# A change to a kernel

A Trainium2 kernel in Tile. Each change is traced through the code before it is run; then its result is given, and at the end why.

## The inputs

From the reference program:

~~~python
D_MODEL = 1024
BATCH = 1
SEQ = 1024
DEPTH = 2
DEC_BATCH = 8
DEC_SEQ = 1
PAST_LEN = 8192
PAGE_SIZE = 128
N_EVEN = (DEPTH + 1) // 2
N_ODD = DEPTH // 2
EPS = 1e-6
A_WIDTH = D_MODEL
A_HEAD_DIM = 64
A_HEADS = A_WIDTH // A_HEAD_DIM
A_GROUPS = 2
A_STATE = 128
A_CONV = 4
A_CONV_DIM = A_WIDTH + 2 * A_GROUPS * A_STATE
SSD_CHUNK = 128
B_WIDTH = D_MODEL
B_CHUNK = 128
B_GROUPS = B_WIDTH // 128
C_WIDTH = D_MODEL
C_CONV = 31
D_WIDTH = D_MODEL
D_HEADS = 16
D_BLOCK = D_WIDTH // D_HEADS
D_CONV = 4
LRU_C = 8.0
EVEN_IN = 2 * A_WIDTH + 2 * A_GROUPS * A_STATE + A_HEADS + 3 * B_WIDTH
EVEN_MIX = A_WIDTH + B_WIDTH
EVEN_SPLITS = [A_WIDTH, A_WIDTH + A_CONV_DIM, A_WIDTH + A_CONV_DIM + A_HEADS,
               A_WIDTH + A_CONV_DIM + A_HEADS + B_WIDTH,
               A_WIDTH + A_CONV_DIM + A_HEADS + 2 * B_WIDTH]
ODD_IN = 3 * C_WIDTH + 2 * D_WIDTH
ODD_MIX = C_WIDTH + D_WIDTH
ODD_SPLITS = [C_WIDTH, 2 * C_WIDTH, 3 * C_WIDTH, 3 * C_WIDTH + D_WIDTH]
~~~

## The kernel

This version passes the check below. Parts that the changes do not touch are left out, as marked.

~~~python
from contextlib import ExitStack
import concourse.bass as bass
import concourse.tile as tile
from concourse import mybir
from concourse._compat import with_exitstack
from concourse.masks import make_identity
F32 = mybir.dt.float32
F32R = mybir.dt.float32r
AF = mybir.ActivationFunctionType
OP = mybir.AluOpType
P = 128
L = 1024
NS = 8
NT = L + NS
CH = NT // 3
NB = 8
NC = 8
EPS = 1e-6
WPRI = 700
NTAG = {"xy": 8, "bc": 4, "S": 1, "xx": 2, "ce": 1, "cb": 2, "ld": 2, "ws": 2, "mt": 4}
RELU_ACT = 4
CPRI = 4000
PROW = {}
# ... lines 24 to 27 left out
    PROW[_n] = _r
    _r += _k
PR_ALL = _r
PROW["bc_w"] = _r
PROW["bc_b"] = _r + 4
PR_BC = _r + 5
S_SSD, S_LRUC, S_LRU, S_BC = 0, 24, 48, 56
SR_ALL, SR_BC = 56, 80
@with_exitstack
def tile_trunk(ctx, tc, a, o):
    nc = tc.nc
    V, S, T, G, SY = nc.vector, nc.scalar, nc.tensor, nc.gpsimd, nc.sync
    cp = ctx.enter_context(tc.tile_pool(name="cp", bufs=1))
    wp = ctx.enter_context(tc.tile_pool(name="wp", bufs=2))
    hp = ctx.enter_context(tc.tile_pool(name="hp", bufs=1))
    sp = ctx.enter_context(tc.tile_pool(name="sp", bufs=2))
    pp = ctx.enter_context(tc.tile_pool(name="pp", bufs=1, space=bass.MemoryType.PSUM))
    dp = ctx.enter_context(tc.tile_pool(name="dp", bufs=1, space=bass.MemoryType.DRAM))
    def blk(tag, name, shape=None, dt=F32):
        return hp.tile(shape or [P, NT], dt, name=name, tag=tag, bufs=NTAG[tag])
    def bank(tag, name):
        return pp.tile([P, 512], F32, name=name, tag=tag, bufs=4 if tag == "mm" else 2)
    def dram(name, shape):
        return dp.tile(shape, F32, name=name, tag=name, bufs=1)
    def rowt(name):
        return sp.tile([38, P], F32, name=name, tag="rows", bufs=3)
    def rowb(src, off, n, parts=P):
        return bass.AP(tensor=src.tensor, offset=src.offset + off, ap=[[0, parts], [1, n]])
    def tok(c):
        return (P, c * P) if c < 8 else (NS, L)
    ident = cp.tile([P, P], F32, name="ident")
    make_identity(nc, ident)
    tri = cp.tile([P, P], F32, name="tri")
    one1 = cp.tile([P, 1], F32, name="one1")
# ... lines 62 to 65 left out
    epsc = cp.tile([P, 1], F32, name="epsc")
    V.memset(epsc, EPS)
    hnh = cp.tile([P, NB, NT], F32R, name="hnh")
    hnl = cp.tile([P, NB, NT], F32R, name="hnl")
    hn = [(hnh[:, k, :], hnl[:, k, :]) for k in range(NB)]
    def load_w(src, name):
        n = src.shape[1]
        with tc.high_priority(WPRI):
            raw = wp.tile([P, NB, n], F32, name="wr_" + name, tag="wr")
            SY.dma_start(raw, src.rearrange("(k p) c -> p k c", p=P))
            wh = wp.tile([P, NB, n], F32R, name="wh_" + name, tag="wh")
            S.copy(wh, raw)
            wl = wp.tile([P, NB, n], F32R, name="wl_" + name, tag="wl")
            V.tensor_sub(wl, raw, wh.bitcast(F32))
        return wh, wl
    def chunk(w, xs, c, name, evac, k0=0):
        wh, wl = w
        ps = bank("mm", f"mm_{name}_{c}")
        cs = slice(c * CH, (c + 1) * CH)
        for i in range(NB):
            k = (i + k0) % NB
            xh, xl = xs[k]
            T.matmul(ps[:, :CH], wh[:, k, :], xh[:, cs], start=i == 0, stop=False)
            T.matmul(ps[:, :CH], wh[:, k, :], xl[:, cs], start=False, stop=False)
            T.matmul(ps[:, :CH], wl[:, k, :], xh[:, cs], start=False, stop=i == NB - 1)
        evac(ps[:, :CH], cs)
    def unit(src, xs, name, evac, k0=0):
        w = load_w(src, name)
        for c in range(3):
            chunk(w, xs, c, name, evac, k0)
    def split(src, h, l):
        S.copy(h, src)
        V.tensor_sub(l, src, h.bitcast(F32))
    def act_evac(dst, func, **kw):
        def f(ps, cs):
            S.activation(dst[:, cs], ps, func, **kw)
        return f
    def copy_evac(dst):
        def f(ps, cs):
            S.copy(dst[:, cs], ps)
        return f
    def rstd_bcast(s, n, name):
        ps = bank("sA", "nst_" + name)
        for c in range(9):
            lo = c * P if c < 8 else NT - P
            T.matmul(ps[:, c:c + 1], s[:, lo:lo + P], one1, start=True, stop=True)
        st = sp.tile([P, 9], F32, name="st_" + name, tag="nst")
        S.activation(st, ps[:, :9], AF.Sqrt, bias=epsc, scale=1.0 / n)
        V.reciprocal(st, st)
        R = blk("mt", "R_" + name)
        for q in range(3):
            ps = bank("sA", f"nb_{name}{q}")
            for c in range(q * 4, min(9, q * 4 + 4)):
                i0 = 0 if c < 8 else P - NS
                T.matmul(ps[:, (c % 4) * P:(c % 4) * P + P - i0], st[:, c:c + 1].to_broadcast([P, P]), ident[:, i0:],
                         start=True, stop=True)
            n = 512 if q < 2 else NS
            S.copy(R[:, q * 512:q * 512 + n], ps[:, :n])
        return R
    x_p, x_s = a["x_prompt"][0], a["x_sample"].rearrange("b t d -> (b t) d")
    w_in_e, w_out_e = a["w_in_even"][0], a["w_out_even"][0]
    w_in_o, w_out_o = a["w_in_odd"][0], a["w_out_odd"][0]
    ZC, XC, DTC, UC, VC, GC = 0, 1024, 2560, 2576, 3600, 4624
    GAC, GBC, GCC, XDC, GDC = 0, 1024, 2048, 3072, 4096
    xts = []
    for c in range(9):
        n = P if c < 8 else NS
        xt = blk("xy" if c < 8 else "ws", f"xt{c}", [P, L])
        SY.dma_start(xt[:n], x_p[c * P:(c + 1) * P] if c < 8 else x_s)
        xts.append(xt)
    gb = blk("ws", "gb", [P, L])
    S.dma_start(gb, rowb(a["norm_even"], 0, L))
    for c in range(9):
        n = P if c < 8 else NS
        xt = xts[c]
        xn = blk("mt", f"xn{c}", [P, L])
        st = sp.tile([P, 1], F32, name=f"xst{c}", tag="xst")
# ... lines 143 to 155 left out
    pc = cp.tile([P, NB, PR_BC], F32, name="pc")
    sc = cp.tile([P, NB, SR_BC], F32, name="sc")
    def pcol(name, j, k=0):
        return pc[:, j, PROW[name] + k:PROW[name] + k + 1]
    def load_params():
        pr = blk("bc", "pr", [P, L])
        for name, r in PROW.items():
            if name in ("bc_w", "bc_b", "ssd_d", "ssd_a_log"):
                continue
            src = a[name]
            if name == "ssd_conv_w":
                S.dma_start(pr[r:r + 4], src[0, :, :L])
                S.dma_start(pr[PROW["bc_w"]:PROW["bc_w"] + 4, :512], src[0, :, L:])
            elif name == "ssd_conv_b":
                S.dma_start(pr[r:r + 1], src[:, :L])
                S.dma_start(pr[PROW["bc_b"]:PROW["bc_b"] + 1, :512], src[:, L:])
            elif len(src.shape) == 3:
                S.dma_start(pr[r:r + src.shape[1]], src[0])
            else:
                S.dma_start(pr[r:r + 1], src)
        hrow = sp.tile([2, 16], F32, name="hrow", bufs=1)
        S.dma_start(hrow[0:1], a["ssd_d"])
        S.dma_start(hrow[1:2], a["ssd_a_log"])
        hexp = blk("bc", "hexp", [2, 16, 64])
        V.tensor_copy(hexp, hrow[:, :, None].to_broadcast([2, 16, 64]))
        S.dma_start(pr[PROW["ssd_d"]:PROW["ssd_d"] + 2], hexp.rearrange("p h e -> p (h e)"))
        sr = blk("bc", "sr", [P, L])
        ssc = a["state_ssd_conv"][0].rearrange("b k c -> (b k) c")
        S.dma_start(sr[S_SSD:S_SSD + 24], ssc[:, :L])
        S.dma_start(sr[S_LRUC:S_LRUC + 24], a["state_lru_conv"][0].rearrange("b k c -> (b k) c"))
        S.dma_start(sr[S_LRU:S_LRU + 8], a["state_lru"][0])
        S.dma_start(sr[S_BC:S_BC + 24, :512], ssc[:, L:])
        for t, dst, rb, ra in ((pr, pc, PR_BC, PR_ALL), (sr, sc, SR_BC, SR_ALL)):
            for q in range(2):
                R = rb if q == 0 else ra
                ps = bank("sA", f"pct{rb}{q}")
                for i in range(4):
                    j = q * 4 + i
                    T.transpose(ps[:, i * P:i * P + R], t[:R, j * P:(j + 1) * P], ident[:R, :R])
                V.tensor_copy(dst[:, q * 4:q * 4 + 4, :R], ps.rearrange("p (i t) -> p i t", i=4)[:, :, :R])
    load_params()
    res0 = dram("res0", [NB, P, NT])
    def keep_x():
        for c in range(9):
            n = P if c < 8 else NS
            xo = blk("ld", f"xo{c}", [P, NB, P])
            for q in range(2):
                ps = bank("sB", f"xT{c}{q}")
                for i in range(4):
                    j = q * 4 + i
                    T.transpose(ps[:, i * P:i * P + n], xts[c][:n, j * P:(j + 1) * P], ident[:n, :n])
                S.copy(xo[:, q * 4:q * 4 + 4, :n], ps.rearrange("p (i t) -> p i t", i=4)[:, :, :n])
            SY.dma_start(res0[:, :, c * P:c * P + n].rearrange("j p t -> p j t"), xo[:, :, :n])
    def tail_rows(t, lo, n, name, *outs):
        ps = bank("sA", "tl_" + name)
        T.transpose(ps[:n, :P], t[:, lo:lo + n], ident)
        rows = rowt("rows_" + name)
        S.copy(rows[:n], ps[:n, :P])
        i = 0
        for dst in outs:
            m = dst.shape[0]
            SY.dma_start(dst, rows[i:i + m])
            i += m
    def conv4(rw, dst, w, bcol, srow, j):
        pw, pb = PROW[w], PROW[bcol]
        col = lambda k: pc[:, j, pw + k:pw + k + 1]
        S.activation(dst, rw, AF.Identity, bias=pc[:, j, pb:pb + 1], scale=col(3))
        for k in range(3):
            d = 3 - k
            V.scalar_tensor_tensor(dst[:, d:L], rw[:, :L - d], col(k), dst[:, d:L], op0=OP.mult, op1=OP.add)
        st = sc[:, j, srow:srow + 24].rearrange("p (b k) -> p k b", k=3)
        for k in range(3):
            V.scalar_tensor_tensor(dst[:, L:], st[:, k, :], col(k), dst[:, L:], op0=OP.mult, op1=OP.add)
    def x_post(rw, col, j, bc, dst, name):
        conv4(rw, dst, "bc_w" if bc else "ssd_conv_w", "bc_b" if bc else "ssd_conv_b", S_BC if bc else S_SSD, j)
        S.activation(dst, dst, AF.Silu)
        tail_rows(rw, L - 3, 11, name, o["ssd_conv_prompt"][0, 0, :, col:col + P], o["ssd_conv_sample"][0, :, 2, col:col + P])
    def x_unit(col, j, bc, dst, name):
        rw = blk("mt", f"rw_{name}")
        unit(w_in_e[:, XC + col:XC + col + P], hn, name, copy_evac(rw))
        x_post(rw, col, j, bc, dst, name)
    Bm, Cm, xy = [None, None], [None, None], [None] * 8
    bcs = dram("bcs", [4, NS, P])
    def b_unit(g):
        Bm[g] = blk("bc", f"B{g}")
        x_unit(1024 + g * P, g, True, Bm[g], f"B{g}")
    def c_unit(g):
        Cm[g] = blk("bc", f"C{g}")
        x_unit(1280 + g * P, 2 + g, True, Cm[g], f"C{g}")
    def bc_rows(g):
        ps = bank("sA", f"bcs{g}")
        T.transpose(ps[:NS, :P], Bm[g][:, L:], ident)
        T.transpose(ps[:NS, P:2 * P], Cm[g][:, L:], ident)
        for i in range(2):
            t = rowt(f"bcr{g}{i}")
            S.copy(t[:NS], ps[:NS, i * P:(i + 1) * P])
            SY.dma_start(bcs[2 * g + i], t[:NS])
    def xj(j):
        xy[j] = blk("xy", f"x{j}")
        x_unit(j * P, j, False, xy[j], f"x{j}")
    Bm[0], Cm[0] = blk("bc", "B0"), blk("bc", "C0")
    rws = [blk("mt", "rw_B0"), blk("mt", "rw_C0")]
    ws = [load_w(w_in_e[:, XC + 1024:XC + 1152], "B0"), load_w(w_in_e[:, XC + 1280:XC + 1408], "C0")]
    for c in range(3):
# ... lines 260 to 263 left out
    dt = cp.tile([P, 144], F32, name="dt")
    dA = cp.tile([P, 128], F32, name="dA")
    csv = cp.tile([P, 128], F32, name="csv")
    dec = cp.tile([P, 128], F32, name="dec")
    dtot = cp.tile([P, 128], F32, name="dtot")
    sel = cp.tile([32, 16], F32, name="sel")
    dtb = cp.tile([P, 16], F32, name="dtb")
    ea = cp.tile([P, 16], F32, name="ea")
    csd = dram("csd", [8, 16, P])
    def softplus(dst, t, n, name):
        tm = blk("ld", "spt_" + name, [P, 4, n])
        e, s, s2, p = (tm[:, i, :] for i in range(4))
        V.scalar_tensor_tensor(e, t, -1.0, t, op0=OP.mult, op1=OP.max)
        S.activation(e, e, AF.Exp, scale=-1.0)
        V.tensor_scalar(s, e, 2.0, None, op0=OP.add)
# ... lines 279 to 284 left out
        V.scalar_tensor_tensor(p, p, 1.0, s, op0=OP.add, op1=OP.mult)
        V.tensor_scalar(e, t, 0.0, None, op0=OP.max)
        V.scalar_tensor_tensor(dst, p, 2.0, e, op0=OP.mult, op1=OP.add)
    def dt_unit():
        draw = blk("mt", "draw", [32, NT])
        with tc.high_priority(WPRI):
            raw = wp.tile([P, NB, 16], F32, name="wr_dt", tag="wr")
            SY.dma_start(raw, w_in_e[:, DTC:DTC + 16].rearrange("(k p) c -> p k c", p=P))
            whl = wp.tile([P, NB, 32], F32R, name="wh_dt", tag="wh")
            S.copy(whl[:, :, :16], raw)
            V.tensor_sub(whl[:, :, 16:], raw, whl[:, :, :16].bitcast(F32))
        for c in range(3):
            ps = bank("mm", f"mm_dt{c}")
            cs = slice(c * CH, (c + 1) * CH)
            for k, (xh, xl) in enumerate(hn):
                T.matmul(ps[:32, :CH], whl[:, k, :], xh[:, cs], start=k == 0, stop=False)
                T.matmul(ps[:16, :CH], whl[:, k, :16], xl[:, cs], start=False, stop=k == NB - 1)
            S.copy(draw[:, cs], ps[:32, :CH])
        V.tensor_add(sel, ident[:32, :16], ident[:32, 16:32])
        S.dma_start(dtb, rowb(a["ssd_dt_bias"], 0, 16))
        S.dma_start(ea, rowb(a["ssd_a_log"], 0, 16))
        S.activation(ea, ea, AF.Exp)
        ps = bank("sA", "dtT")
        T.matmul(ps[:, 128:144], draw[:, :P], sel, start=True, stop=True)
        for c in range(9):
            n, lo = tok(c)
            T.matmul(ps[:n, c * 16:(c + 1) * 16], draw[:, lo:lo + n], sel, start=True, stop=True)
        dtr = blk("ld", "dtr", [P, 144])
        V.tensor_add(dtr.rearrange("p (c h) -> p c h", h=16), ps[:, :144].rearrange("p (c h) -> p c h", h=16),
                     dtb[:, None, :].to_broadcast([P, 9, 16]))
        softplus(dt, dtr, 144, "dt")
        V.scalar_tensor_tensor(dA.rearrange("p (c h) -> p c h", h=16), dt[:, :128].rearrange("p (c h) -> p c h", h=16),
                               -1.0, ea[:, None, :].to_broadcast([P, 8, 16]), op0=OP.mult, op1=OP.mult)
        ps = bank("sA", "cs")
        T.matmul(ps[:, :128], tri, dA, start=True, stop=True)
        T.matmul(ps[:, 128:256], ones, dA, start=True, stop=True)
        V.tensor_copy(csv, ps[:, :128])
        V.tensor_sub(dec, ps[:, 128:256], csv)
        S.activation(dec, dec, AF.Exp)
        S.activation(dtot, ps[:, 128:256], AF.Exp)
        csT = blk("ld", "csT", [16, 8, P])
        for q in range(2):
            ps = bank("sA", f"csT{q}")
            for i in range(4):
                c = q * 4 + i
                T.matmul(ps[:16, i * P:(i + 1) * P], dA[:, c * 16:(c + 1) * 16], tri, start=True, stop=True)
            S.copy(csT[:, q * 4:q * 4 + 4, :], ps[:16].rearrange("p (i t) -> p i t", i=4))
        SY.dma_start(csd.rearrange("c h l -> h c l"), csT)
    st2 = blk("S", "st2", [P, 2, 512])
    def ssd_group(g):
        h0 = g * 8
        st = st2[:, g, :]
        for c in range(NC):
# ... lines 338 to 351 left out
            bt = sp.tile([P, P], F32, name="bt" + tg, tag="bt")
            S.copy(bt, pb[:, :P])
            cbm = sp.tile([P, P], F32, name="cbm" + tg, tag="cbm")
# ... lines 355 to 378 left out
                V.scalar_tensor_tensor(xy[j][:, cs], xy[j][:, cs], pcol("ssd_d", j), py[:, i * P:(i + 1) * P],
                                       op0=OP.mult, op1=OP.add)
# ... lines 381 to 395 left out
    dtc = cp.tile([P, NB, NS], F32, name="dtc")
    dAc = cp.tile([P, NB, NS], F32, name="dAc")
    def sample_dt():
        ps = bank("sA", "dtc")
        dx = blk("ld", "dx", [NS, 16, 64])
        V.tensor_copy(dx, dt[:NS, 128:144, None].to_broadcast([NS, 16, 64]))
        dx = dx.rearrange("p h e -> p (h e)")
        for j in range(NB):
            T.matmul(ps[:, j * NS:(j + 1) * NS], dx[:, j * P:(j + 1) * P], ident[:NS, :NS], start=True, stop=True)
        V.tensor_copy(dtc, ps[:, :64].rearrange("p (j b) -> p j b", j=NB))
        eac = sp.tile([P, NB], F32, name="eac", bufs=1)
        S.activation(eac, pc[:, :, PROW["ssd_a_log"]], AF.Exp)
        V.scalar_tensor_tensor(dAc, dtc, -1.0, eac[:, :, None].to_broadcast([P, NB, NS]), op0=OP.mult, op1=OP.mult)
        S.activation(dAc, dAc, AF.Exp)
    def ssd_sample(g):
        bb = blk("xx", f"bb{g}", [P, NS, P])
        SY.dma_start(bb, rowb(bcs, 2 * g * NS * P, NS * P).rearrange("p (b n) -> p b n", b=NS))
        cb = blk("xx", f"cbb{g}", [P, NS, P])
        SY.dma_start(cb, rowb(bcs, (2 * g + 1) * NS * P, NS * P).rearrange("p (b n) -> p b n", b=NS))
        for i in range(4):
# ... lines 416 to 418 left out
            xd = sp.tile([P, 2, NS], F32, name=f"xds{j}", tag="xds")
# ... lines 420 to 427 left out
            V.scalar_tensor_tensor(xy[j][:, L:], xy[j][:, L:], pcol("ssd_d", j), xd[:, 1], op0=OP.mult, op1=OP.add)
# ... lines 429 to 432 left out
    mv = cp.tile([P, NB, 2], F32, name="mv")
    vsT = cp.tile([P, NB, NS], F32, name="vsT")
# ... lines 435 to 447 left out
        ps = bank("sA", f"vTs{j}")
# ... lines 449 to 452 left out
    def v_norm():
        for c in range(8):
            V.bn_aggr(mv[:, c, :], bst[:, c].rearrange("p j s -> p (j s)"))
        S.activation(mv[:, :, 1], mv[:, :, 1], AF.Sqrt, bias=epsc)
        V.reciprocal(mv[:, :, 1], mv[:, :, 1])
        vs = blk("mt", "vs", [NS, L])
        SY.dma_start(vs, vsd)
        b2 = sp.tile([NS, 2, 6], F32, name="vsb", bufs=1)
        for q in range(2):
            V.bn_stats(b2[:, q, :], vs[:, q * 512:(q + 1) * 512])
        m2 = sp.tile([NS, 2], F32, name="vsm", bufs=1)
        V.bn_aggr(m2, b2.rearrange("p q s -> p (q s)"))
        S.activation(m2[:, 1:2], m2[:, 1:2], AF.Sqrt, bias=epsc[:NS])
        V.reciprocal(m2[:, 1:2], m2[:, 1:2])
        V.tensor_scalar(vs, vs, m2[:, 0:1], m2[:, 1:2], op0=OP.subtract, op1=OP.mult)
        ps = bank("sA", "vsT")
        for j in range(8):
            T.transpose(ps[:, j * NS:(j + 1) * NS], vs[:, j * P:(j + 1) * P], ident[:NS, :NS])
        V.tensor_copy(vsT, ps[:, :64].rearrange("p (j b) -> p j b", j=NB))
        lgb = blk("mt", "lgb", [NS, L])
        S.dma_start(lgb, rowb(a["gmlp_ln_g"], 0, L, NS))
        V.tensor_mul(vs, lgb, vs)
        lbb = blk("mt", "lbb", [NS, L])
        S.dma_start(lbb, rowb(a["gmlp_ln_b"], 0, L, NS))
        V.tensor_add(vs, vs, lbb)
        SY.dma_start(o["gmlp_v_sample"].rearrange("a b t d -> (a b t) d"), vs)
    w00 = cp.tile([P, NB], F32, name="w00")
    gw = cp.tile([P, NB], F32, name="gw")
    mixw = {}
    def mix_weights():
        wsr = blk("ld", "wsr", [P, NB, P])
        S.dma_start(wsr, a["gmlp_w_s"][0].rearrange("g t s -> t g s"))
        wsT = blk("ws", "wsT", [P, NB, P])
        for q in range(2):
            ps = bank("sA", f"wsT{q}")
            for i in range(4):
                T.transpose(ps[:, i * P:(i + 1) * P], wsr[:, q * 4 + i, :], ident)
            V.tensor_mul(wsT[:, q * 4:q * 4 + 4, :], ps.rearrange("p (i t) -> p i t", i=4),
                         tri[:, None, :].to_broadcast([P, 4, P]))
        bsb = blk("ld", "bsb", [P, NB, P])
        S.dma_start(bsb, rowb(a["gmlp_b_s"], 0, L).rearrange("p (g t) -> p g t", g=NB))
        biasT = blk("ws", "biasT", [P, NB, P])
        for q in range(2):
            ps = bank("sA", f"rs{q}")
            T.matmul(ps, ones, wsT[:, q * 4:q * 4 + 4, :].rearrange("p g t -> p (g t)"), start=True, stop=True)
            for i in range(4):
                g = q * 4 + i
                V.scalar_tensor_tensor(biasT[:, g, :], ps[:, i * P:(i + 1) * P], pcol("gmlp_ln_b", g), bsb[:, g, :],
                                       op0=OP.mult, op1=OP.add)
        S.dma_start(w00, bass.AP(tensor=a["gmlp_w_s"].tensor, offset=a["gmlp_w_s"].offset, ap=[[0, P], [P * P, NB]]))
        V.tensor_mul(gw, w00, pc[:, :, PROW["gmlp_ln_g"]])
        mixw["w"], mixw["b"] = wsT, biasT
    mbd = dram("mbd", [NB, P, NT])
    def u_unit(g):
        u = blk("mt", f"u{g}")
        unit(w_in_e[:, UC + g * P:UC + (g + 1) * P], hn, f"u{g}", act_evac(u, AF.Gelu_apprx_tanh))
        vl = blk("ld", f"vl{g}", [P, NB, P])
        SY.dma_start(vl, vd[g])
        for c in range(8):
            V.tensor_scalar(vl[:, c, :], vl[:, c, :], mv[:, c, 0:1], mv[:, c, 1:2], op0=OP.subtract, op1=OP.mult)
        return u, vl
# ... lines 514 to 532 left out
    SY.dma_start(o["ssd_conv_sample"][0, :, 0:2, :], a["state_ssd_conv"][0, :, 1:3, :])
    sample_dt()
    bc_rows(0)
    def after(gens):
        while gens:
            try:
                next(gens[0])
                return
            except StopIteration:
                gens.pop(0)
    def run(seq, gens):
        for f, *args in seq:
            f(*args)
            after(gens)
# ... lines 547 to 556 left out
    for g in range(8):
# ... lines 558 to 563 left out
    def z_unit(j):
        t = blk("mt", f"sz{j}")
        unit(w_in_e[:, ZC + j * P:ZC + (j + 1) * P], hn, f"z{j}", act_evac(t, AF.Silu))
        V.tensor_mul(xy[j], xy[j], t)
        S.activation(t, xy[j], AF.Square)
        return t
    atags = (("bc", "xx"), ("bc", "xx"), ("bc", "ce"), ("bc", "ws"))
    dtags = (("mt", "xx"), ("mt", "xx"), ("mt", "ld"), ("mt", "ld"))
    def pair(tags, i, name):
        return blk(tags[i][0], "h_" + name, dt=F32R), blk(tags[i][1], "l_" + name, dt=F32R)
    def reload(src, dst, tag, name):
        t = blk(tag, name)
        SY.dma_start(t, src)
        split(t, *dst)
    mb, ma = [None] * 8, [None] * 8
    for g in range(2):
        acc = None
        for i in range(4):
# ... lines 582 to 586 left out
            if g == 1:
                mb[i] = pair(atags, i, f"mb{i}")
                reload(mbd[i], mb[i], "ld", f"mbl{i}")
        R = rstd_bcast(acc, 512, f"ga{g}")
        for i in range(4):
            j = g * 4 + i
            V.scalar_tensor_tensor(xy[j], xy[j], pcol("ssd_norm", j), R, op0=OP.mult, op1=OP.mult)
    for i in range(4):
        mb[4 + i] = hn[i]
        reload(mbd[4 + i], mb[4 + i], "ld", f"mbl{4 + i}")
        ma[4 + i] = hn[4 + i]
        split(xy[4 + i], *ma[4 + i])
    def out_pass(w, row0, mixes, res, name, dst, k0=0):
        for j in range(NB):
            r = blk("cb", f"r_{name}{j}")
            SY.dma_start(r, res[j])
            t = dst(j, r)
            def evac(ps, cs, t=t, r=r):
                V.tensor_add(t[:, cs], ps, r[:, cs])
            unit(w[row0:row0 + L, j * P:(j + 1) * P], mixes, f"{name}{j}", evac, k0)
            yield j, t
    res1, res2, res3 = (dram(f"res{i}", [NB, P, NT]) for i in (1, 2, 3))
    for j, t in out_pass(w_out_e, 1024, mb, res0, "ob", lambda j, r: r):
        SY.dma_start(res1[j], t)
    for i in range(4):
        ma[i] = pair(atags, i, f"ma{i}")
        split(xy[i], *ma[i])
    acc, xT2 = None, []
    for j, t in out_pass(w_out_e, 0, ma, res1, "oa", lambda j, r: blk("xy", f"x2_{j}"), 4):
        SY.dma_start(res2[j], t)
        xT2.append(t)
        sq = blk("mt", f"sq{j}")
        S.activation(sq, t, AF.Square)
        if acc is None:
            acc = sq
        else:
            V.tensor_add(acc, acc, sq)
    R = rstd_bcast(acc, 1024, "odd")
    for j in range(NB):
        V.scalar_tensor_tensor(xT2[j], xT2[j], pcol("norm_odd", j), R, op0=OP.mult, op1=OP.mult)
        split(xT2[j], *hn[j])
    ctok = dram("ctok", [NT, L])
    mdd = dram("mdd", [NB, P, NT])
    SY.dma_start(o["ccv_sample"][0, :, 0:29, :], a["state_ccv"][0, :, 1:30, :])
    SY.dma_start(o["lru_conv_sample"][0, :, 0:2, :], a["state_lru_conv"][0, :, 1:3, :])
    cvec = cp.tile([P, NB, 2], F32, name="cvec")
    nl = sp.tile([P, NB], F32, name="nl", bufs=1)
    V.tensor_scalar(nl, pc[:, :, PROW["lru_lambda"]], -1.0, None, op0=OP.mult)
    spl = sp.tile([P, NB], F32, name="spl", bufs=1)
# ... lines 636 to 639 left out
    for q, tag in enumerate(("S", "ws")):
        bd = blk(tag, f"bd{q}", [P, 2, 4, P])
        V.memset(bd, 0.0)
        for m, wn in enumerate(("lru_wa", "lru_wx")):
            for e in range(2):
                src = a[wn]
                for i in range(4):
                    S.dma_start(bd[e * 64:(e + 1) * 64, m, i, e * 64:(e + 1) * 64], src[0, 2 * (q * 4 + i) + e])
        bds.append(bd)
    def c_block(j):
        sb = blk("xy", f"gl{j}")
        unit(w_in_o[:, GBC + j * P:GBC + (j + 1) * P], hn, f"gb{j}", act_evac(sb, AF.Sigmoid))
        def evac(ps, cs):
            V.tensor_mul(sb[:, cs], ps, sb[:, cs])
        unit(w_in_o[:, GAC + j * P:GAC + (j + 1) * P], hn, f"ga{j}", evac)
        js = slice(j * P, (j + 1) * P)
        tail_rows(sb, L - 30, 38, f"cc{j}", o["ccv_prompt"][0, 0, :, js], o["ccv_sample"][0, :, 29, js])
        conv31(j, sb)
    def conv31(j, gl):
        w = lambda k: pcol("ccv_w", j, k)
        c = blk("bc", f"c{j}")
        S.activation(c, gl, AF.Identity, bias=pcol("ccv_b", j), scale=w(30))
        rows = blk("ce", f"ccs{j}", [120, 2, P])
        SY.dma_start(rows, a["state_ccv"][0, :, :, j * P:(j + 1) * P].rearrange("(i b) k c -> (b k) i c", i=2))
        ps = bank("sB", f"ccsT{j}")
        for i in range(2):
            T.transpose(ps[:, i * 120:(i + 1) * 120], rows[:, i, :], ident[:120, :120])
        pr_ = blk("ce", f"ccp{j}", [P, NS, 30])
        V.tensor_mul(pr_, ps[:, :240].rearrange("p (b k) -> p b k", k=30),
                     pc[:, j:j + 1, PROW["ccv_w"]:PROW["ccv_w"] + 30].to_broadcast([P, NS, 30]))
        rd = sp.tile([P, NS], F32, name=f"ccr{j}", tag="ccr")
        V.tensor_reduce(rd, pr_, axis=mybir.AxisListType.X, op=OP.add)
        V.tensor_add(c[:, L:], c[:, L:], rd)
        with tc.high_priority(-CPRI):
            for k in range(29, -1, -1):
                d = 30 - k
                V.scalar_tensor_tensor(c[:, d:L], gl[:, :L - d], w(k), c[:, d:L], op0=OP.mult, op1=OP.add)
        stg = blk("bc", f"cs{j}", [P, NB, P])
        for q in range(2):
            ps = bank("sB", f"cT{j}{q}")
            for i in range(4):
                T.transpose(ps[:, i * P:(i + 1) * P], c[:, (q * 4 + i) * P:(q * 4 + i + 1) * P], ident)
            S.copy(stg[:, q * 4:q * 4 + 4, :], ps.rearrange("p (i t) -> p i t", i=4))
        SY.dma_start(ctok[:L, j * P:(j + 1) * P].rearrange("(i p) c -> p i c", p=P), stg)
        ps = bank("sB", f"cTs{j}")
        T.transpose(ps[:NS, :P], c[:, L:], ident)
        r = blk("ce", f"css{j}", [NS, P])
        S.copy(r, ps[:NS, :P])
        SY.dma_start(ctok[L:, j * P:(j + 1) * P], r)
# ... lines 689 to 698 left out
        bd = bds[j // 4]
# ... lines 700 to 708 left out
        S.activation(av, r, AF.Exp, scale=cvec[:, j, 0:1])
        S.activation(r, r, AF.Tanh, scale=cvec[:, j, 1:2])
        hv = blk("mt", f"hv{j}")
        S.activation(hv, av, AF.Square)
        V.scalar_tensor_tensor(r, hv, 1.0, r, op0=OP.add, op1=OP.mult)
# ... lines 714 to 725 left out
    sgc, md, mc = [], [None] * 8, [None] * 8
# ... lines 727 to 734 left out
    for i in range(4):
        md[4 + i] = hn[i]
        reload(mdd[4 + i], md[4 + i], "cb", f"mdl{4 + i}")
    for j, t in out_pass(w_out_o, 1024, md, res2, "od", lambda j, r: r):
        SY.dma_start(res3[j], t)
    for q in range(3):
        cn = []
        for c in (range(q * 4, q * 4 + 4) if q < 2 else [8]):
# ... lines 743 to 745 left out
            b2 = sp.tile([P, 2, 6], F32, name=f"cb{c}", tag="cbst")
            for e in range(2):
                V.bn_stats(b2[:n, e, :], t[:n, e * 512:(e + 1) * 512])
            m2 = sp.tile([P, 2], F32, name=f"cm{c}", tag="cmv")
# ... lines 750 to 755 left out
        for j in range(8):
# ... lines 757 to 759 left out
            yc = blk("ce", f"yc{j}{q}", [P, 512])
            S.activation(yc[:, :n], ps[:, :n], AF.Silu, bias=pcol("ccv_ln_b", j), scale=pcol("ccv_ln_g", j))
            V.tensor_mul(sgc[j][:, q * 512:q * 512 + n], sgc[j][:, q * 512:q * 512 + n], yc[:, :n])
    for j in range(8):
        mc[j] = hn[4 + j] if j < 4 else pair(dtags, j - 4, f"mc{j}")
        split(sgc[j], *mc[j])
    fb = blk("ws", "fb", [P, L])
    S.dma_start(fb, rowb(a["final_norm"], 0, L))
    xT3 = [t for _, t in out_pass(w_out_o, 0, mc, res3, "oc", lambda j, r: blk("xy", f"x3_{j}"))]
    for c in range(9):
        n, lo = tok(c)
        y = blk("bc", f"y{c}", [P, L])
        st = sp.tile([P, 3], F32, name=f"fst{c}", tag="fst")
# ... lines 773 to 782 left out
        for q in range(2):
            qs = slice(q * 512, (q + 1) * 512)
            V.scalar_tensor_tensor(y[:n, qs], pss[q][:n], st[:n, 2:3], fb[:n, qs], op0=OP.mult, op1=OP.mult)
        SY.dma_start(o["y_prompt"][0, c * P:(c + 1) * P] if c < 8 else o["y_sample"].rearrange("b t d -> (b t) d"), y[:n])
_INS = ['x_prompt', 'x_sample', 'state_ssm', 'state_ssd_conv', 'state_ccv', 'state_lru_conv', 'state_lru',
        'norm_even', 'w_in_even', 'ssd_conv_w', 'ssd_conv_b', 'ssd_dt_bias', 'ssd_a_log', 'ssd_d', 'ssd_norm',
        'gmlp_ln_g', 'gmlp_ln_b', 'gmlp_w_s', 'gmlp_b_s', 'w_out_even',
        'norm_odd', 'w_in_odd', 'ccv_w', 'ccv_b', 'ccv_ln_g', 'ccv_ln_b',
        'lru_conv_w', 'lru_conv_b', 'lru_wa', 'lru_ba', 'lru_wx', 'lru_bx', 'lru_lambda', 'w_out_odd', 'final_norm']
_OUTS = [('y_prompt', (1, 1024, 1024)), ('y_sample', (8, 1, 1024)), ('ssm_prompt', (1, 1, 16, 64, 128)),
# ... lines 793 to 796 left out
def kernel(**inputs):
# ... lines 798 to 802 left out
    for name in _INS:
        v = np.ascontiguousarray(inputs[name])
        arrays[f"in_{name}_dram"] = v
        src = nc.dram_tensor(f"in_{name}_dram", v.shape, mybir.dt.from_np(v.dtype), kind="ExternalInput").ap()
        a[name] = src.rearrange("(o d) -> o d", o=1) if len(v.shape) == 1 else src
    for i, (name, shape) in enumerate(_OUTS):
        o[name] = nc.dram_tensor(f"out_{i}_dram", shape, F32, kind="ExternalOutput").ap()
# ... lines 810 to 814 left out
~~~

## The check

Each version is built for the chip and then run in the instruction-level simulator with its race detector on. The run must end, and the outputs must be finite and agree with the reference within bounds. A version can fail by a data race, a semaphore race, a deadlock, NaN or inf, wrong values, a read of memory that it has not written, or a refusal by the build. The simulator fills memory that was never written with NaN and refuses most reads of bytes that still belong to an earlier tile. Tile gives a tile its slot at its first write; tiles of one tag take their slots in the order in which the code first writes them, while other ready work may be reordered; a deadlock over slots is found when the kernel is built.

## Change 1, to the kernel above

~~~diff
--- before.py
+++ after.py
@@ -68,14 +68,17 @@
     hnh = cp.tile([P, NB, NT], F32R, name="hnh")
     hnl = cp.tile([P, NB, NT], F32R, name="hnl")
     hn = [(hnh[:, k, :], hnl[:, k, :]) for k in range(NB)]
-    def load_w(src, name):
-        n = src.shape[1]
-        with tc.high_priority(WPRI):
-            raw = wp.tile([P, NB, n], F32, name="wr_" + name, tag="wr")
+    def load_w(src, name, tags=None, pri=WPRI):
+        with tc.high_priority(pri):
+            raw = wp.tile([P, NB, P], F32, name="wr_" + name, tag="wr")
             SY.dma_start(raw, src.rearrange("(k p) c -> p k c", p=P))
-            wh = wp.tile([P, NB, n], F32R, name="wh_" + name, tag="wh")
+            if tags is None:
+                wh = wp.tile([P, NB, P], F32R, name="wh_" + name, tag="wh")
+                wl = wp.tile([P, NB, P], F32R, name="wl_" + name, tag="wl")
+            else:
+                wh = blk(tags[0], "wh_" + name, [P, NB, P], F32R)
+                wl = blk(tags[1], "wl_" + name, [P, NB, P], F32R)
             S.copy(wh, raw)
-            wl = wp.tile([P, NB, n], F32R, name="wl_" + name, tag="wl")
             V.tensor_sub(wl, raw, wh.bitcast(F32))
         return wh, wl
     def chunk(w, xs, c, name, evac, k0=0):
@@ -104,37 +107,46 @@
         def f(ps, cs):
             S.copy(dst[:, cs], ps)
         return f
-    def rstd_bcast(s, n, name):
+    def windows(lo, width):
+        out = []
+        for w in range(0, width, P):
+            m = min(P, width - w)
+            out.append((lo + w + m - P, P - m, w))
+        return out
+    def rstd_bcast(R, s, n, lo, width, name):
+        win = windows(lo, width)
         ps = bank("sA", "nst_" + name)
-        for c in range(9):
-            lo = c * P if c < 8 else NT - P
-            T.matmul(ps[:, c:c + 1], s[:, lo:lo + P], one1, start=True, stop=True)
-        st = sp.tile([P, 9], F32, name="st_" + name, tag="nst")
-        S.activation(st, ps[:, :9], AF.Sqrt, bias=epsc, scale=1.0 / n)
+        for i, (w0, _, _) in enumerate(win):
+            T.matmul(ps[:, i:i + 1], s[:, w0:w0 + P], one1, start=True, stop=True)
+        st = sp.tile([P, 9], F32, name="st_" + name, tag="nst")[:, :len(win)]
+        S.activation(st, ps[:, :len(win)], AF.Sqrt, bias=epsc, scale=1.0 / n)
         V.reciprocal(st, st)
-        R = blk("mt", "R_" + name)
-        for q in range(3):
+        for q in range(0, len(win), 4):
             ps = bank("sA", f"nb_{name}{q}")
-            for c in range(q * 4, min(9, q * 4 + 4)):
-                i0 = 0 if c < 8 else P - NS
-                T.matmul(ps[:, (c % 4) * P:(c % 4) * P + P - i0], st[:, c:c + 1].to_broadcast([P, P]), ident[:, i0:],
-                         start=True, stop=True)
-            n = 512 if q < 2 else NS
-            S.copy(R[:, q * 512:q * 512 + n], ps[:, :n])
+            end = 0
+            for i in range(q, min(len(win), q + 4)):
+                _, i0, w = win[i]
+                end = w + P - i0
+                T.matmul(ps[:, w - q * P:end - q * P], st[:, i:i + 1].to_broadcast([P, P]), ident[:, i0:], start=True, stop=True)
+            S.copy(R[:, lo + q * P:lo + end], ps[:, :end - q * P])
         return R
     x_p, x_s = a["x_prompt"][0], a["x_sample"].rearrange("b t d -> (b t) d")
     w_in_e, w_out_e = a["w_in_even"][0], a["w_out_even"][0]
     w_in_o, w_out_o = a["w_in_odd"][0], a["w_out_odd"][0]
     ZC, XC, DTC, UC, VC, GC = 0, 1024, 2560, 2576, 3600, 4624
     GAC, GBC, GCC, XDC, GDC = 0, 1024, 2048, 3072, 4096
-    xts = []
+    xts, ws = [], []
     for c in range(9):
         n = P if c < 8 else NS
         xt = blk("xy" if c < 8 else "ws", f"xt{c}", [P, L])
         SY.dma_start(xt[:n], x_p[c * P:(c + 1) * P] if c < 8 else x_s)
         xts.append(xt)
-    gb = blk("ws", "gb", [P, L])
-    S.dma_start(gb, rowb(a["norm_even"], 0, L))
+        if c == 0:
+            gb = blk("ws", "gb", [P, L])
+            SY.dma_start(gb, rowb(a["norm_even"], 0, L))
+        if c in (2, 3):
+            col = XC + 1024 + (c - 2) * 256
+            ws.append(load_w(w_in_e[:, col:col + P], "BC"[c - 2] + "0", None, 0))
     for c in range(9):
         n = P if c < 8 else NS
         xt = xts[c]
@@ -164,27 +176,27 @@
                 continue
             src = a[name]
             if name == "ssd_conv_w":
-                S.dma_start(pr[r:r + 4], src[0, :, :L])
-                S.dma_start(pr[PROW["bc_w"]:PROW["bc_w"] + 4, :512], src[0, :, L:])
+                SY.dma_start(pr[r:r + 4], src[0, :, :L])
+                SY.dma_start(pr[PROW["bc_w"]:PROW["bc_w"] + 4, :512], src[0, :, L:])
             elif name == "ssd_conv_b":
-                S.dma_start(pr[r:r + 1], src[:, :L])
-                S.dma_start(pr[PROW["bc_b"]:PROW["bc_b"] + 1, :512], src[:, L:])
+                SY.dma_start(pr[r:r + 1], src[:, :L])
+                SY.dma_start(pr[PROW["bc_b"]:PROW["bc_b"] + 1, :512], src[:, L:])
             elif len(src.shape) == 3:
-                S.dma_start(pr[r:r + src.shape[1]], src[0])
+                SY.dma_start(pr[r:r + src.shape[1]], src[0])
             else:
-                S.dma_start(pr[r:r + 1], src)
+                SY.dma_start(pr[r:r + 1], src)
         hrow = sp.tile([2, 16], F32, name="hrow", bufs=1)
-        S.dma_start(hrow[0:1], a["ssd_d"])
-        S.dma_start(hrow[1:2], a["ssd_a_log"])
+        SY.dma_start(hrow[0:1], a["ssd_d"])
+        SY.dma_start(hrow[1:2], a["ssd_a_log"])
         hexp = blk("bc", "hexp", [2, 16, 64])
         V.tensor_copy(hexp, hrow[:, :, None].to_broadcast([2, 16, 64]))
-        S.dma_start(pr[PROW["ssd_d"]:PROW["ssd_d"] + 2], hexp.rearrange("p h e -> p (h e)"))
+        SY.dma_start(pr[PROW["ssd_d"]:PROW["ssd_d"] + 2], hexp.rearrange("p h e -> p (h e)"))
         sr = blk("bc", "sr", [P, L])
         ssc = a["state_ssd_conv"][0].rearrange("b k c -> (b k) c")
-        S.dma_start(sr[S_SSD:S_SSD + 24], ssc[:, :L])
-        S.dma_start(sr[S_LRUC:S_LRUC + 24], a["state_lru_conv"][0].rearrange("b k c -> (b k) c"))
-        S.dma_start(sr[S_LRU:S_LRU + 8], a["state_lru"][0])
-        S.dma_start(sr[S_BC:S_BC + 24, :512], ssc[:, L:])
+        SY.dma_start(sr[S_SSD:S_SSD + 24], ssc[:, :L])
+        SY.dma_start(sr[S_LRUC:S_LRUC + 24], a["state_lru_conv"][0].rearrange("b k c -> (b k) c"))
+        SY.dma_start(sr[S_LRU:S_LRU + 8], a["state_lru"][0])
+        SY.dma_start(sr[S_BC:S_BC + 24, :512], ssc[:, L:])
         for t, dst, rb, ra in ((pr, pc, PR_BC, PR_ALL), (sr, sc, SR_BC, SR_ALL)):
             for q in range(2):
                 R = rb if q == 0 else ra
@@ -193,7 +205,6 @@
                     j = q * 4 + i
                     T.transpose(ps[:, i * P:i * P + R], t[:R, j * P:(j + 1) * P], ident[:R, :R])
                 V.tensor_copy(dst[:, q * 4:q * 4 + 4, :R], ps.rearrange("p (i t) -> p i t", i=4)[:, :, :R])
-    load_params()
     res0 = dram("res0", [NB, P, NT])
     def keep_x():
         for c in range(9):
@@ -253,9 +264,9 @@
     def xj(j):
         xy[j] = blk("xy", f"x{j}")
         x_unit(j * P, j, False, xy[j], f"x{j}")
+    load_params()
     Bm[0], Cm[0] = blk("bc", "B0"), blk("bc", "C0")
     rws = [blk("mt", "rw_B0"), blk("mt", "rw_C0")]
-    ws = [load_w(w_in_e[:, XC + 1024:XC + 1152], "B0"), load_w(w_in_e[:, XC + 1280:XC + 1408], "C0")]
     for c in range(3):
         for i in range(2):
             chunk(ws[i], hn, c, "BC"[i] + "0", copy_evac(rws[i]))
@@ -301,8 +312,8 @@
                 T.matmul(ps[:16, :CH], whl[:, k, :16], xl[:, cs], start=False, stop=k == NB - 1)
             S.copy(draw[:, cs], ps[:32, :CH])
         V.tensor_add(sel, ident[:32, :16], ident[:32, 16:32])
-        S.dma_start(dtb, rowb(a["ssd_dt_bias"], 0, 16))
-        S.dma_start(ea, rowb(a["ssd_a_log"], 0, 16))
+        SY.dma_start(dtb, rowb(a["ssd_dt_bias"], 0, 16))
+        SY.dma_start(ea, rowb(a["ssd_a_log"], 0, 16))
         S.activation(ea, ea, AF.Exp)
         ps = bank("sA", "dtT")
         T.matmul(ps[:, 128:144], draw[:, :P], sel, start=True, stop=True)
@@ -470,10 +481,10 @@
             T.transpose(ps[:, j * NS:(j + 1) * NS], vs[:, j * P:(j + 1) * P], ident[:NS, :NS])
         V.tensor_copy(vsT, ps[:, :64].rearrange("p (j b) -> p j b", j=NB))
         lgb = blk("mt", "lgb", [NS, L])
-        S.dma_start(lgb, rowb(a["gmlp_ln_g"], 0, L, NS))
+        SY.dma_start(lgb, rowb(a["gmlp_ln_g"], 0, L, NS))
         V.tensor_mul(vs, lgb, vs)
         lbb = blk("mt", "lbb", [NS, L])
-        S.dma_start(lbb, rowb(a["gmlp_ln_b"], 0, L, NS))
+        SY.dma_start(lbb, rowb(a["gmlp_ln_b"], 0, L, NS))
         V.tensor_add(vs, vs, lbb)
         SY.dma_start(o["gmlp_v_sample"].rearrange("a b t d -> (a b t) d"), vs)
     w00 = cp.tile([P, NB], F32, name="w00")
@@ -481,7 +492,7 @@
     mixw = {}
     def mix_weights():
         wsr = blk("ld", "wsr", [P, NB, P])
-        S.dma_start(wsr, a["gmlp_w_s"][0].rearrange("g t s -> t g s"))
+        SY.dma_start(wsr, a["gmlp_w_s"][0].rearrange("g t s -> t g s"))
         wsT = blk("ws", "wsT", [P, NB, P])
         for q in range(2):
             ps = bank("sA", f"wsT{q}")
@@ -490,7 +501,7 @@
             V.tensor_mul(wsT[:, q * 4:q * 4 + 4, :], ps.rearrange("p (i t) -> p i t", i=4),
                          tri[:, None, :].to_broadcast([P, 4, P]))
         bsb = blk("ld", "bsb", [P, NB, P])
-        S.dma_start(bsb, rowb(a["gmlp_b_s"], 0, L).rearrange("p (g t) -> p g t", g=NB))
+        SY.dma_start(bsb, rowb(a["gmlp_b_s"], 0, L).rearrange("p (g t) -> p g t", g=NB))
         biasT = blk("ws", "biasT", [P, NB, P])
         for q in range(2):
             ps = bank("sA", f"rs{q}")
@@ -499,7 +510,7 @@
                 g = q * 4 + i
                 V.scalar_tensor_tensor(biasT[:, g, :], ps[:, i * P:(i + 1) * P], pcol("gmlp_ln_b", g), bsb[:, g, :],
                                        op0=OP.mult, op1=OP.add)
-        S.dma_start(w00, bass.AP(tensor=a["gmlp_w_s"].tensor, offset=a["gmlp_w_s"].offset, ap=[[0, P], [P * P, NB]]))
+        SY.dma_start(w00, bass.AP(tensor=a["gmlp_w_s"].tensor, offset=a["gmlp_w_s"].offset, ap=[[0, P], [P * P, NB]]))
         V.tensor_mul(gw, w00, pc[:, :, PROW["gmlp_ln_g"]])
         mixw["w"], mixw["b"] = wsT, biasT
     mbd = dram("mbd", [NB, P, NT])
@@ -530,7 +541,6 @@
     dt_unit()
     for j in range(4):
         xj(j)
-    SY.dma_start(o["ssd_conv_sample"][0, :, 0:2, :], a["state_ssd_conv"][0, :, 1:3, :])
     sample_dt()
     bc_rows(0)
     def after(gens):
@@ -554,6 +564,9 @@
     run([(v_unit, 5), (v_unit, 6), (v_unit, 7)], gens)
     v_norm()
     mix_weights()
+    SY.dma_start(o["ssd_conv_sample"][0, :, 0:2, :], a["state_ssd_conv"][0, :, 1:3, :])
+    SY.dma_start(o["ccv_sample"][0, :, 0:29, :], a["state_ccv"][0, :, 1:30, :])
+    SY.dma_start(o["lru_conv_sample"][0, :, 0:2, :], a["state_lru_conv"][0, :, 1:3, :])
     for g in range(8):
         u, vl = u_unit(g)
         after(gens)
@@ -587,7 +600,7 @@
             if g == 1:
                 mb[i] = pair(atags, i, f"mb{i}")
                 reload(mbd[i], mb[i], "ld", f"mbl{i}")
-        R = rstd_bcast(acc, 512, f"ga{g}")
+        R = rstd_bcast(blk("mt", f"R{g}"), acc, 512, 0, NT, f"ga{g}")
         for i in range(4):
             j = g * 4 + i
             V.scalar_tensor_tensor(xy[j], xy[j], pcol("ssd_norm", j), R, op0=OP.mult, op1=OP.mult)
@@ -596,39 +609,68 @@
         reload(mbd[4 + i], mb[4 + i], "ld", f"mbl{4 + i}")
         ma[4 + i] = hn[4 + i]
         split(xy[4 + i], *ma[4 + i])
-    def out_pass(w, row0, mixes, res, name, dst, k0=0):
-        for j in range(NB):
-            r = blk("cb", f"r_{name}{j}")
-            SY.dma_start(r, res[j])
-            t = dst(j, r)
-            def evac(ps, cs, t=t, r=r):
-                V.tensor_add(t[:, cs], ps, r[:, cs])
-            unit(w[row0:row0 + L, j * P:(j + 1) * P], mixes, f"{name}{j}", evac, k0)
-            yield j, t
+    def out_pass(w, row0, mixes, res, name, dst, k0=0, extra=(), full=None, part=None):
+        nb = NB - (len(extra) + 2 if extra else 0)
+        def prep(j, tags=None, pri=WPRI):
+            wt = load_w(w[row0:row0 + L, j * P:(j + 1) * P], f"{name}{j}", tags, pri)
+            t = dst(j)
+            SY.dma_start(t, res[j])
+            def evac(ps, cs):
+                V.tensor_add(t[:, cs], ps, t[:, cs])
+            return wt, t, evac
+        for j in range(nb):
+            wt, t, evac = prep(j)
+            for c in range(3):
+                chunk(wt, mixes, c, f"{name}{j}", evac, k0)
+            full(j, t)
+        us = [prep(j, (None, None, *extra)[j - nb]) for j in range(nb, NB)]
+        for c in range(3) if us else ():
+            for i, (wt, t, evac) in enumerate(us):
+                chunk(wt, mixes, c, f"{name}{nb + i}", evac, k0)
+            part(c, [(nb + i, t) for i, (_, t, _) in enumerate(us)])
     res1, res2, res3 = (dram(f"res{i}", [NB, P, NT]) for i in (1, 2, 3))
-    for j, t in out_pass(w_out_e, 1024, mb, res0, "ob", lambda j, r: r):
-        SY.dma_start(res1[j], t)
+    def store_to(dst):
+        return lambda j, t: SY.dma_start(dst[j], t)
+    out_pass(w_out_e, 1024, mb, res0, "ob", lambda j: blk("cb", f"rb{j}"), full=store_to(res1))
     for i in range(4):
         ma[i] = pair(atags, i, f"ma{i}")
         split(xy[i], *ma[i])
-    acc, xT2 = None, []
-    for j, t in out_pass(w_out_e, 0, ma, res1, "oa", lambda j, r: blk("xy", f"x2_{j}"), 4):
+    xT2 = [None] * NB
+    nrm = {}
+    def xdst(j):
+        xT2[j] = blk("xy", f"x2_{j}")
+        return xT2[j]
+    def oa_full(j, t):
         SY.dma_start(res2[j], t)
-        xT2.append(t)
         sq = blk("mt", f"sq{j}")
         S.activation(sq, t, AF.Square)
-        if acc is None:
-            acc = sq
+        if j == 0:
+            nrm["acc"] = sq
         else:
-            V.tensor_add(acc, acc, sq)
-    R = rstd_bcast(acc, 1024, "odd")
-    for j in range(NB):
-        V.scalar_tensor_tensor(xT2[j], xT2[j], pcol("norm_odd", j), R, op0=OP.mult, op1=OP.mult)
-        split(xT2[j], *hn[j])
+            V.tensor_add(nrm["acc"], nrm["acc"], sq)
+    def oa_part(c, ts):
+        cs = slice(c * CH, (c + 1) * CH)
+        acc = nrm["acc"]
+        if c == 0:
+            nrm["sq"] = blk("mt", "sqp")
+        for i, (j, t) in enumerate(ts):
+            sq = nrm["sq"][:, (i + c) % 3 * CH:((i + c) % 3 + 1) * CH]
+            S.activation(sq, t[:, cs], AF.Square)
+            V.tensor_add(acc[:, cs], acc[:, cs], sq)
+            if c == 2:
+                SY.dma_start(res2[j], t)
+        if c == 0:
+            nrm["R"] = blk("mt", "Rodd")
+            nrm["tmp"] = blk("mt", "hntmp")
+        R, tmp = nrm["R"], nrm["tmp"]
+        rstd_bcast(R, acc, 1024, c * CH, CH, f"odd{c}")
+        for j in range(NB):
+            ts_ = slice((j % 3) * CH, (j % 3 + 1) * CH)
+            V.scalar_tensor_tensor(tmp[:, ts_], xT2[j][:, cs], pcol("norm_odd", j), R[:, cs], op0=OP.mult, op1=OP.mult)
+            split(tmp[:, ts_], hnh[:, j, cs], hnl[:, j, cs])
+    out_pass(w_out_e, 0, ma, res1, "oa", xdst, 4, (("ld", "ld"), ("S", "ws")), oa_full, oa_part)
     ctok = dram("ctok", [NT, L])
     mdd = dram("mdd", [NB, P, NT])
-    SY.dma_start(o["ccv_sample"][0, :, 0:29, :], a["state_ccv"][0, :, 1:30, :])
-    SY.dma_start(o["lru_conv_sample"][0, :, 0:2, :], a["state_lru_conv"][0, :, 1:3, :])
     cvec = cp.tile([P, NB, 2], F32, name="cvec")
     nl = sp.tile([P, NB], F32, name="nl", bufs=1)
     V.tensor_scalar(nl, pc[:, :, PROW["lru_lambda"]], -1.0, None, op0=OP.mult)
@@ -644,14 +686,24 @@
             for e in range(2):
                 src = a[wn]
                 for i in range(4):
-                    S.dma_start(bd[e * 64:(e + 1) * 64, m, i, e * 64:(e + 1) * 64], src[0, 2 * (q * 4 + i) + e])
+                    SY.dma_start(bd[e * 64:(e + 1) * 64, m, i, e * 64:(e + 1) * 64], src[0, 2 * (q * 4 + i) + e])
         bds.append(bd)
     def c_block(j):
         sb = blk("xy", f"gl{j}")
-        unit(w_in_o[:, GBC + j * P:GBC + (j + 1) * P], hn, f"gb{j}", act_evac(sb, AF.Sigmoid))
-        def evac(ps, cs):
+        wb = load_w(w_in_o[:, GBC + j * P:GBC + (j + 1) * P], f"gb{j}")
+        wa = load_w(w_in_o[:, GAC + j * P:GAC + (j + 1) * P], f"ga{j}")
+        eb = act_evac(sb, AF.Sigmoid)
+        def ea_(ps, cs):
             V.tensor_mul(sb[:, cs], ps, sb[:, cs])
-        unit(w_in_o[:, GAC + j * P:GAC + (j + 1) * P], hn, f"ga{j}", evac)
+        if j == 0:
+            for c in range(3):
+                chunk(wb, hn, c, f"gb{j}", eb)
+                chunk(wa, hn, c, f"ga{j}", ea_)
+        else:
+            for c in range(3):
+                chunk(wb, hn, c, f"gb{j}", eb)
+            for c in range(3):
+                chunk(wa, hn, c, f"ga{j}", ea_)
         js = slice(j * P, (j + 1) * P)
         tail_rows(sb, L - 30, 38, f"cc{j}", o["ccv_prompt"][0, 0, :, js], o["ccv_sample"][0, :, 29, js])
         conv31(j, sb)
@@ -735,8 +787,6 @@
     for i in range(4):
         md[4 + i] = hn[i]
         reload(mdd[4 + i], md[4 + i], "cb", f"mdl{4 + i}")
-    for j, t in out_pass(w_out_o, 1024, md, res2, "od", lambda j, r: r):
-        SY.dma_start(res3[j], t)
     for q in range(3):
         cn = []
         for c in (range(q * 4, q * 4 + 4) if q < 2 else [8]):
@@ -760,15 +810,22 @@
             yc = blk("ce", f"yc{j}{q}", [P, 512])
             S.activation(yc[:, :n], ps[:, :n], AF.Silu, bias=pcol("ccv_ln_b", j), scale=pcol("ccv_ln_g", j))
             V.tensor_mul(sgc[j][:, q * 512:q * 512 + n], sgc[j][:, q * 512:q * 512 + n], yc[:, :n])
-    for j in range(8):
-        mc[j] = hn[4 + j] if j < 4 else pair(dtags, j - 4, f"mc{j}")
+    for j in range(4):
+        mc[j] = hn[4 + j]
+        split(sgc[j], *mc[j])
+    out_pass(w_out_o, 1024, md, res2, "od", lambda j: blk("cb", f"rd{j}"), full=store_to(res3))
+    for j in range(4, 8):
+        mc[j] = pair(dtags, j - 4, f"mc{j}")
         split(sgc[j], *mc[j])
     fb = blk("ws", "fb", [P, L])
-    S.dma_start(fb, rowb(a["final_norm"], 0, L))
-    xT3 = [t for _, t in out_pass(w_out_o, 0, mc, res3, "oc", lambda j, r: blk("xy", f"x3_{j}"))]
-    for c in range(9):
+    SY.dma_start(fb, rowb(a["final_norm"], 0, L))
+    xT3 = [None] * NB
+    def x3dst(j):
+        xT3[j] = blk("xy", f"x3_{j}")
+        return xT3[j]
+    def final_tok(c):
         n, lo = tok(c)
-        y = blk("bc", f"y{c}", [P, L])
+        y = blk(("ce", "S", "ws")[c % 3], f"y{c}", [P, L])
         st = sp.tile([P, 3], F32, name=f"fst{c}", tag="fst")
         pss = []
         for q in range(2):
@@ -784,6 +841,10 @@
             qs = slice(q * 512, (q + 1) * 512)
             V.scalar_tensor_tensor(y[:n, qs], pss[q][:n], st[:n, 2:3], fb[:n, qs], op0=OP.mult, op1=OP.mult)
         SY.dma_start(o["y_prompt"][0, c * P:(c + 1) * P] if c < 8 else o["y_sample"].rearrange("b t d -> (b t) d"), y[:n])
+    def oc_part(c, ts):
+        for t in ((0, 1), (2, 3, 4), (5, 6, 7, 8))[c]:
+            final_tok(t)
+    out_pass(w_out_o, 0, mc, res3, "oc", x3dst, 0, (("bc", "bc"), ("bc", "bc")), lambda j, t: None, oc_part)
 _INS = ['x_prompt', 'x_sample', 'state_ssm', 'state_ssd_conv', 'state_ccv', 'state_lru_conv', 'state_lru',
         'norm_even', 'w_in_even', 'ssd_conv_w', 'ssd_conv_b', 'ssd_dt_bias', 'ssd_a_log', 'ssd_d', 'ssd_norm',
         'gmlp_ln_g', 'gmlp_ln_b', 'gmlp_w_s', 'gmlp_b_s', 'w_out_even',
~~~

### Trace

1. The diff in order.
- `load_w`: fixed shape `[P, NB, P]`; optional `tags` through `blk`, and `pri`.
- `windows` and `rstd_bcast`: column ranges, caller's R, sA banks.
- Input loop: `gb` (ws) before `xt8`; B0/C0 weights loaded at c = 2, 3.
- Many `S.dma_start` become `SY.dma_start`. `load_params()` moves below the helper definitions. The old `ws = [...]` goes.
- Three state-to-output DMAs move to after `mix_weights`.
- The gated norm passes its own R (mt).
- `out_pass`: in-place residual; last four blocks interleaved with `extra` tags. `oa_part` normalises per chunk into hnh/hnl.
- `c_block`: both weights loaded first; j = 0 interleaves.
- The `od` pass moves behind the q loop; `mc[0..3]` is split before it, `mc[4..7]` after.
- Final tokens use ce/S/ws and run inside `oc_part`.

2. `load_w`. Every visible caller slices 128 columns; `dt_unit` has its own 16-column load, so the fixed n fits. `v_unit` is partly left out. `wh` is written by `S.copy(wh, raw)` before `wh.bitcast(F32)` is read. The extra tiles are 4096 bytes in tags that already hold `[P, NT]` (4128) or `[P, L]` tiles, so no tag grows visibly. `pri=0` is a value between the positive and negative ones already given to `high_priority`.

3. `windows(0, 1032)`: w = 0 gives (0, 0, 0), w = 512 gives (512, 0, 512), and the last, w = 1024 with m = 8, gives (904, 120, 1024). At q = 8 the output is `ps[:, 0:8]` and the copy goes to R[1024:1032]. This equals the old code. `windows(344, 344)` gives (344,0,0), (472,0,128), (560,40,256). The last output is columns 256:344, 88 wide, from `ident[:, 40:]`. Output t takes st row 40 + t, which is token 560 + 40 + t = 600 + t, and R gets 344 + 256 + t = 600 + t. For c = 0 the last window begins at 216, for c = 2 at 904; both stay in their own chunk. Does a window read an acc column not yet summed? No: 560..687 lies inside 344..687. Each matmul has `start=True, stop=True` in disjoint columns, so cleared bits harm nothing, as the Trainium skill's PSUM page says of groups that do not accumulate. 344 columns fit one bank.

4. Input loop. ws has 2 slots: `gb`, then `xt8`. Both were live together before too. `col` is XC+1024 at c = 2 and XC+1280 at c = 3, the old columns. wh and wl have 2 slots each, taken by B0 and C0 until their three chunks end; the next weights come later in code. The chunk loop reads `ws[i]`, now filled earlier.

5. `load_params()` runs before `Bm[0], Cm[0]`, so the bc order is still pr, hexp, sr, B0, C0. Only definitions and the `res0`/`bcs` allocations stand between the old and new place. `pc` and `sc` are first read visibly after it. The rows written to `pr` are the same. The `SY` queue carries plain copies with no cast or accumulate, which the DMA page permits from SP. Issue order gives no completion order, but Tile derives the waits from the tiles, the `hexp` to `pr` copy included.

6. The moved output copies touch `ccv_sample` rows 0..28 while `tail_rows` writes row 29; `lru_conv_sample` and `ssd_conv_sample` rows 0..1 likewise stand beside row 2. The bytes are disjoint.

7. `out_pass` without extra: nb = 8, `us` is empty, and the loop iterates over `()`. In ob, `t` is in cb (2 slots); `SY.dma_start(t, res[j])` writes it before `V.tensor_add(t[:, cs], ps, t[:, cs])`. The add has one PSUM input and exact in-place overlap. `evac` closes over the locals of its own `prep` call, so the lost default arguments do not matter.

8. oa: extra has 2 entries, so nb = 8 - 4 = 4 and `us` holds j = 4..7 with tags None, None, (ld, ld), (S, ws). wh/wl: 2 slots, j = 4 and 5. ld: 2 slots, both for j = 6; the `mbl` reloads are finished. S: 1 slot; st2's use is the earlier SSD stage. ws: 2 slots, `l_ma3` and `wl_oa7`; `l_mb3` ended with ob. Do `bd0` (S) and `bd1` (ws) collide? They are first written later in code and wait for releases that do not depend on them. wr rotates, since a raw tile is released after its split.

9. mt in oa, 4 slots: sq0 (acc), sq1, sq2, sq3, then sqp, Rodd, hntmp. sq1..3 each end with their add. Live at the peak: acc, sqp, Rodd, hntmp, exactly four. No fifth is needed before c = 2 ends.

10. Does `oa_part` overwrite an operand still needed? `ma[4 + i] = hn[4 + i]`, and part c writes `hnh[:, j, cs]` for all j. At c = 0 it writes columns 0..343 of blocks 4..7. All matmuls on those columns, for j = 0..3 over all chunks and j = 4..7 at c = 0, precede it; the c = 1 matmuls read 344..687. At c = 2 it writes 688..1031 after the last readers. Tile orders those write-after-read pairs. Normalised values go to `tmp`, so `xT2` stays unnormalised for `res2[j]`, stored at c == 2 after its last evacuation. acc over cs has j = 0..3 whole and 4..7 added before `rstd_bcast`. The values hold.

11. `c_block` holds two wh and two wl tiles, exactly the slots. In each chunk the sigmoid writes `sb[:, cs]` before the multiply reads it. xy slots of x2_j are free once part 2 ends.

12. Could the moved `od` pass hold slots that the q loop needs? md[0..3] and the `cn` tiles are allocated in left-out lines. md[4..7] is hn[0..3]. The reload goes through cb rather than ld, which fits md pairs in dtags: mt 4, xx 2, ld 2, all held until od. The q loop visibly needs ce for `yc`; dtags has no ce. If `cn` sat in mt, four tiles would wait for md, whose last reader comes later: a deadlock only if that reader depended on the `cn` tiles. The printed lines do not show that tag, so this remains a risk and not a finding.

13. `mc[0..3]` = hn[4..7] is split before od, which reads hn[0..3]; no overlap. `mc[4..7]` takes mt, xx, ld after od, the last reader of md. sgc is read by its splits before x3_j takes its xy slots.

14. oc: j = 6, 7 need four bc tiles, all 4 slots. The final y tiles left bc, which makes room. y tags: ce y0, y3, y6; S y1, y4, y7; ws y2, y5, y8 beside fb. bd0 and bd1 ended with `d_block`. Each y is released by its own DMA.

15. Token coverage: part 0 has 344 columns ready and runs tokens to 255; part 1 has 688 and runs to 639; part 2 runs 640..1031. `final_tok` reads only finished columns of all eight xT3.

16. Weighing. No printed line gives a fault. The riskiest new access is the hn write beneath a live `ma` in `oa_part`, closed by `cs = slice(c * CH, (c + 1) * CH)` together with the chunk-outer order. The remaining danger is a slot cycle around the moved od pass, which would show as a deadlock at build. The forecast is a pass, with deadlock as the second possibility.

Verdict before the run: it passes the check (chance of passing: 77 in 100).

### Result

The version passed the check.

## Why change 1 passed

A near version deadlocked:

~~~text
DeadlockException: Deadlock detected!
Tile ccs0_7986 (needed by I-7987, InstDMACopy from kernel.py::716) is waiting for a slot of tag 'ce' of pool 'hp' (bufs=1); all of that tag's slots are held by l_ma2_6891.
Tile spt_lam_7754 (needed by I-7755, InstTensorScalarPtr from kernel.py::287) is waiting for a slot of tag 'ld' of pool 'hp' (bufs=2); all of that tag's slots are held by wh_oa6_7281, wl_oa6_7282.
Tile r_oa6_7285 (needed by I-7286, InstDMACopy from kernel.py::617) is waiting for a slot of tag 'cb' of pool 'hp' (bufs=2); all of that tag's slots are held by r_oa4_7267, r_oa5_7276.
[cut]
~~~

From that version to this one:

~~~diff
--- before.py
+++ after.py
@@ -614,9 +614,8 @@
         def prep(j, tags=None, pri=WPRI):
             wt = load_w(w[row0:row0 + L, j * P:(j + 1) * P], f"{name}{j}", tags, pri)
-            r = blk("cb", f"r_{name}{j}")
-            SY.dma_start(r, res[j])
-            t = dst(j, r)
+            t = dst(j)
+            SY.dma_start(t, res[j])
             def evac(ps, cs):
-                V.tensor_add(t[:, cs], ps, r[:, cs])
+                V.tensor_add(t[:, cs], ps, t[:, cs])
             return wt, t, evac
         for j in range(nb):
@@ -633,5 +632,5 @@
     def store_to(dst):
         return lambda j, t: SY.dma_start(dst[j], t)
-    out_pass(w_out_e, 1024, mb, res0, "ob", lambda j, r: r, full=store_to(res1))
+    out_pass(w_out_e, 1024, mb, res0, "ob", lambda j: blk("cb", f"rb{j}"), full=store_to(res1))
     for i in range(4):
         ma[i] = pair(atags, i, f"ma{i}")
@@ -639,5 +638,5 @@
     xT2 = [None] * NB
     nrm = {}
-    def xdst(j, r):
+    def xdst(j):
         xT2[j] = blk("xy", f"x2_{j}")
         return xT2[j]
@@ -815,5 +814,5 @@
         mc[j] = hn[4 + j]
         split(sgc[j], *mc[j])
-    out_pass(w_out_o, 1024, md, res2, "od", lambda j, r: r, full=store_to(res3))
+    out_pass(w_out_o, 1024, md, res2, "od", lambda j: blk("cb", f"rd{j}"), full=store_to(res3))
     for j in range(4, 8):
         mc[j] = pair(dtags, j - 4, f"mc{j}")
@@ -822,5 +821,5 @@
     SY.dma_start(fb, rowb(a["final_norm"], 0, L))
     xT3 = [None] * NB
-    def x3dst(j, r):
+    def x3dst(j):
         xT3[j] = blk("xy", f"x3_{j}")
         return xT3[j]
~~~

The easiest place to break is the interleaved end of the `oa` pass. `extra` has 2 entries, so `nb` is 4 and `us` prepares j = 4..7 before any of their chunks. Each chunk c visits all four, so none of the four residuals is finished before c = 2.

In the near version the residual was `r = blk("cb", f"r_{name}{j}")`, and `NTAG` gives cb 2 slots. The message says so: `r_oa6` waits for cb, held by `r_oa4` and `r_oa5`. Those two are released only after their c = 2 additions, whose `mm` banks come in code order behind those of blocks 6 and 7 for c = 0 and c = 1; these fill all four `mm` banks, and their additions need `r_oa6` and `r_oa7`. The other waits are consequences: `ccs0` on `l_ma2`, still an operand of the pass, and `spt_lam` on `wh_oa6` and `wl_oa6`, which the stalled block keeps.

Here `t = dst(j)` and `SY.dma_start(t, res[j])` load the residual into its destination, and `V.tensor_add(t[:, cs], ps, t[:, cs])` adds in place. In `oa` that is `blk("xy", f"x2_{j}")`: eight tiles live in 8 slots, since the `split` calls before the pass are the last printed readers of the old `xy` tiles. `oc` likely needed the same cure through `x3dst`. The rule, slots against tiles live at once, comes from the code and the message.

On a chip. No chip run of this version is shown, and a pass in the simulator leaves that open.

The trace in hindsight. The forecast was right. 

Step 7 came nearest: it reads the in-place load and add, but counts cb only for `ob`. Step 8 counts wh, wl, ld, S and ws for blocks 4..7 and leaves out where their four residuals live. No step counts the eight x2 tiles against the 8 xy slots, and step 16 names the `hn` write instead, which steps 10 and 16 close soundly.

Steps 12 and 13 rest on left-out lines (the tags of the `cn` and `sgc` tiles), as does step 6 for row 2 of `lru_conv_sample`. The pass settles the slot-cycle doubt of step 12.

To carry over. When a loop over blocks is turned into chunk-outer order, count for each tag every tile a block keeps until its last chunk, residuals included, times the blocks interleaved, plus tiles kept from before, against that tag's slots.
